# A change to a kernel

A Trainium2 kernel in raw Bass. Each change is traced through the code before it is run; then its result is given, and at the end why.

## The inputs

From the reference program:

~~~python
D_MODEL = 1024
BATCH = 1
SEQ = 1024
DEPTH = 1
DEC_BATCH = 8
DEC_SEQ = 8
PAST_LEN = 256
PAGE_SIZE = 128
D_MIX = D_MODEL
D_CONV = D_MIX // 2
CONV_W = 3
N_HEADS = 8
HEAD_DIM = (D_MIX - D_CONV) // N_HEADS
N_IDX_HEADS = 8
IDX_DIM = 64
TOPK_MAX = 256
Q_BLOCK = 128
ROPE_THETA = 10000.0
N_MEM = 256
MEM_HEADS = 4
MEM_HEAD_DIM = D_MODEL // MEM_HEADS
D_FF = 2816
EPS = 1e-6
ATTN_SCALE = HEAD_DIM ** -0.5
MEM_SCALE = MEM_HEAD_DIM ** -0.5
IDX_SCALE = (N_IDX_HEADS * IDX_DIM) ** -0.5
PROJ_SIZES = (D_CONV, D_CONV, D_CONV, N_HEADS * HEAD_DIM, N_HEADS * HEAD_DIM, N_HEADS * HEAD_DIM, N_IDX_HEADS * IDX_DIM, IDX_DIM, N_IDX_HEADS)
D_IN = 3 * D_CONV + 3 * N_HEADS * HEAD_DIM + N_IDX_HEADS * IDX_DIM + IDX_DIM + N_IDX_HEADS
kernel_name = 'hybrid_conv_dsa_memory_convffn_step'
~~~

The reference program's inputs, by name, type and shape:

~~~text
x_prompt: float32 [1, 1024, 1024]
x_sample: float32 [8, 8, 1024]
cache_k: float32 [1, 20, 128, 8, 64]
cache_v: float32 [1, 20, 128, 8, 64]
cache_idx_k: float32 [1, 20, 128, 64]
state_conv_mix: float32 [1, 8, 2, 512]
state_conv_ffn: float32 [1, 8, 2, 2816]
cache_mem_k: float32 [1, 8, 256, 4, 256]
cache_mem_v: float32 [1, 8, 256, 4, 256]
page_table: int32 [8, 2]
mem_prompt: float32 [1, 256, 1024]
g_mix: float32 [1, 1024]
w_in: float32 [1, 1024, 3656]
conv_mix_w: float32 [1, 3, 512]
q_norm_g: float32 [1, 64]
k_norm_g: float32 [1, 64]
w_out: float32 [1, 1024, 1024]
g_mem: float32 [1, 1024]
g_mem_src: float32 [1, 1024]
w_q_mem: float32 [1, 1024, 1024]
w_kv_mem: float32 [1, 1024, 2048]
mq_norm_g: float32 [1, 256]
mk_norm_g: float32 [1, 256]
w_o_mem: float32 [1, 1024, 1024]
g_ffn: float32 [1, 1024]
w_gu: float32 [1, 1024, 5632]
conv_ffn_w: float32 [1, 3, 2816]
conv_ffn_b: float32 [1, 2816]
w_down: float32 [1, 2816, 1024]
~~~

## The kernel

This version passes the check below. Parts that the changes do not touch are left out, as marked.

~~~python
from contextlib import ExitStack
import math
import numpy as np
import concourse.bass as bass
from concourse import mybir
F32 = mybir.dt.float32
F16 = mybir.dt.float16
BF16 = mybir.dt.bfloat16
I32 = mybir.dt.int32
I8 = mybir.dt.int8
ALU = mybir.AluOpType
ACT = mybir.ActivationFunctionType
AX = mybir.AxisListType
P = 128
D = 1024
KT = D // P
# ... lines 17 to 19 left out
T = SEQ + NS
NT = 9
NB = SEQ // P
# ... lines 23 to 29 left out
D_IN = 3656
# ... lines 31 to 55 left out
QB, KB, VB, QIB, KIB = 1536, 2048, 2560, 3072, 3584
def rows(j):
    return P if j < NB else NS
# ... lines 59 to 64 left out
def build(nc, io):
    ctx = ExitStack()
    with ctx:
# ... lines 68 to 93 left out
        def sem(name):
            name = on.get(name, (name, 0))[0]
            if name not in sems:
                sems[name] = ctx.enter_context(nc.semaphore(name))
            return sems[name]
        def upto(name, count):
            return on.get(name, (name, 0))[1] + count
# ... lines 101 to 126 left out
        arena = sb("arena", [P, at // 4], F32)
        def view(region, shift, shape, dt=F32, parts=P):
            size = {F32: 4, I32: 4, F16: 2, BF16: 2, I8: 1}[dt]
            n = int(np.prod(shape))
            a = (off[region] + shift) // 4
            v = arena[0:parts, a:a + n * size // 4]
            if dt != F32:
                v = v.bitcast(dt)
            if len(shape) == 2:
                v = v.rearrange("p (a b) -> p a b", a=shape[0])
            if len(shape) == 3:
                v = v.rearrange("p (a b c) -> p a b c", a=shape[0], b=shape[1])
            return v
        PS = ctx.enter_context(nc.psum_tensor("PS", [P, 8, 512], F32))
        xa_hi, xa_lo = view("XA", 0, [KT, T], F16), view("XA", KT * T * 2, [KT, T], BF16)
# ... lines 142 to 180 left out
        pT_hi = view("QI", 12288, [2, NB, P], F16)
# ... lines 182 to 185 left out
        qm_hi, qm_lo = view("XA", 0, [QM], F16), view("XA", 2 * QM, [QM], BF16)
        qm_all = view("XA", 0, [QM])
        vs_hi, vs_lo = view("QI", 0, [2, 2, DA], F16), view("QI", 4096, [2, 2, DA], BF16)
        sel = view("QI", 8704, [DEC_B * NS], F16, parts=NS)
        p_s = view("QI", 9728, [2, PAST + NS], parts=NS)
        pT_hi_s, pT_lo_s = view("QI", 12288, [2, 3 * NS], F16), view("QI", 13056, [2, 3 * NS], BF16)
        own_mask = view("KI", 3264, [PAST + NS], BF16, parts=NS)
        kt_hi = view("XA", KT * T * 2 + NC_T * T * 2, [2, 4 * PAST], F16)
        kt_lo = view("XA", KT * T * 2 + NC_T * T * 2 + 4096, [2, 4 * PAST], BF16)
        memx = view("XM", 0, [2, D])
        xm_hi, xm_lo = ([view("XM", 4096 * j + shift, [KT, P], dt) for j in range(2)] for shift, dt in ((0, F16), (2048, BF16)))
        mk_hi, mk_lo = view("XM", 0, [KT, NMEM], F16), view("XM", 4096, [KT, NMEM], BF16)
        g_src = view("SP", 0, [D])
        mraws = [view("XA", KT * T * 2 + q * T * 2, [512]) for q in range(4)]
        mtmp = turns[:, 0:16, :].rearrange("p a b -> p (a b)")
        mv0 = view("XA", NC_T * T * 2, [2, D])
        mv_hi, mv_lo = view("QI", 8192, [2, D], F16), view("QI", 12288, [2, D], BF16)
# ... lines 203 to 205 left out
        mq_hi, mq_lo = view("XA", 0, [KT, T], F16), view("XA", KT * T * 2, [KT, T], BF16)
        mlog = view("CT", 0, [2, D])
        mp_hi, mp_lo = view("CT", 8192, [2, KT, P], F16), view("CT", 12288, [2, KT, P], BF16)
        skt_hi, skt_lo = view("W", 0, [DEC_B, 512], F16), view("W", 8192, [DEC_B, 512], BF16)
# ... lines 210 to 213 left out
        svp_hi = [view("QI", 1024 * k, [2, MD], F16) for k in range(DEC_B)]
        svp_lo = [view(r, 1024 * k, [2, MD], BF16) for r in ("KI", "SQ") for k in range(4)]
        ms_rows = view("W", 45056, [2 * NS])
        sp_hi, sp_lo = view("W", 47616, [2 * NS], F16), view("W", 47872, [2 * NS], BF16)
# ... lines 218 to 220 left out
        ffn_hi = view("H", 0, [FT, T], F16)
# ... lines 222 to 226 left out
        s_hi, s_lo = token_sums(F16, 0), token_sums(BF16, 4 * 2 * TC * 2)
        fst = view("W", 2304, [2, KT, P])
# ... lines 229 to 234 left out
        fw_hi = view("W", 32768, [7, 512], F16)
# ... lines 236 to 243 left out
        dw_hi = [view("XA", 22528 * k, [FT * 256], F16) for k in range(2)]
        dw_lo = [view("XA", 11264, [FT * 256], BF16), view("W", 24832, [FT * 256], BF16)]
        res = view("H", fbase, [4, 256])
        outb = view("H", fbase + 4096, [4, 256])
        wst = [view("W", 8192 * k, [4, 512]) for k in range(2)]
# ... lines 249 to 262 stand in the diff
                return sem(self.n(what))
            def load(self, e, n):
                src, width = self.chunks[n]
                for half in range(2):
# ... lines 267 to 270 left out
                    for k, part in enumerate(parts):
                        w = part.shape[1]
                        e.dma_start(wst[half][:, :, c:c + w],
# ... lines 274 to 298 stand in the diff
        w_in, w_out = io["w_in"][0], io["w_out"][0]
        w_kv, w_q, w_o = io["w_kv_mem"][0], io["w_q_mem"][0], io["w_o_mem"][0]
        w_gu, w_down = io["w_gu"][0], io["w_down"][0]
        A_QI, A_KI, A_V, A_CONV, A_Q, A_K = 0, 1, 2, 3, 7, 8
        A = Weights("wa", [(w_in[:, a:b], b - a) for a, b in ((QIB, QIB + 512), (KIB, D_IN), (VB, VB + 512))]
# ... lines 304 to 316 stand in the diff
                self.junk = junk
                self.gain = gb if gain is None else gain
                self.name, self.tiles, self.src, self.hi, self.lo, self.ready = name, tiles, src, hi, lo, ready
# ... lines 320 to 325 left out
            def act_root(self, e, j):
                n = self.tiles[j]
                self.ready(e, j)
                b = self.bank(j)
                if self.junk is None:
                    out = PS[0:n, b:b + 2, :].rearrange("p a b -> p (a b)")
                    if j >= 2:
                        e.wait_ge(sem(self.n("lo")), upto(self.n("lo"), j - 1))
                else:
                    out = self.junk[0:n, :]
                e.activation(out, self.src(j), ACT.Square,
                             accum_out=stat[0:n, j:j + 1]).then_inc(self.s("ss"), 1)
                e.wait_ge(sem(self.n("ss")), upto(self.n("ss"), j + 1))
                e.activation(stat[0:n, 16 + j:17 + j], stat[0:n, j:j + 1], ACT.Sqrt, bias=eps[0:n, :],
                             scale=1.0 / D).then_inc(self.s("rt"), 1)
            def dve_norm(self, e, j, out):
                n = self.tiles[j]
                e.wait_ge(sem(self.n("rt")), upto(self.n("rt"), j + 1))
                e.reciprocal(stat[0:n, 32 + j:33 + j], stat[0:n, 16 + j:17 + j]).then_inc(self.s("rc"), 1)
                e.wait_ge(sem(self.n("rc")), upto(self.n("rc"), j + 1))
                e.scalar_tensor_tensor(out(j), self.src(j), stat[0:n, 32 + j:33 + j], self.gain[0:n, :],
                                       ALU.mult, ALU.mult).then_inc(self.s("xn"), 1)
            def pe_turn(self, e, j, out):
                n = self.tiles[j]
                b = self.bank(j)
                e.wait_ge(sem(self.n("xn")), upto(self.n("xn"), j + 1))
                if self.junk is not None and j >= 2:
                    e.wait_ge(sem(self.n("lo")), upto(self.n("lo"), j - 1))
                for k in range(KT):
                    t = e.transpose(PS[:, b + k // 4, (k % 4) * P:(k % 4) * P + n], out(j)[:, k * P:(k + 1) * P],
                                    ident[0:n, 0:n])
                t.then_inc(self.s("tp"), 1)
# ... lines 358 to 364 left out
            def act_hi(self, e, j):
                e.wait_ge(sem(self.n("tp")), upto(self.n("tp"), j + 1))
                t, hi, lo = self.parts(j)
                e.activation(hi, t, ACT.Copy).then_inc(self.s("hi"), 1)
            def dve_lo(self, e, j):
                e.wait_ge(sem(self.n("hi")), upto(self.n("hi"), j + 1))
                t, hi, lo = self.parts(j)
                e.tensor_tensor(lo, t, hi, ALU.subtract).then_inc(self.s("lo"), 1)
        tiles = [rows(j) for j in range(NT)]
        N1 = Norm("n1", tiles, lambda j: h[0:rows(j), j, :], xa_hi, xa_lo,
# ... lines 375 to 379 left out
        new_ki = [io["o_ikp"][0, 0], io["o_iks"][0].rearrange("b t d -> (b t) d")]
        xs = io["x_sample"].rearrange("b t d -> (b t) d")
# ... lines 382 to 388 stand in the diff
        def group(L):
            return 0 if L < NI1 else 1
# ... lines 391 to 393 left out
        def split_items(L):
            return len([k for k in range(L) if ITEMS[k][1] < NB or ITEMS[k][0] in (A_Q, A_K)])
        DOTS = [(i, hh) for i in range(2, NB) for hh in range(H)]
        ND = len(DOTS)
# ... lines 398 to 404 stand in the diff
        NA = len(ATT)
        def block_before(m):
# ... lines 407 to 426 left out
        B_KV, B_OUT, B_Q = 0, 4, 6
# ... lines 428 to 460 left out
        xparts = {j: v for (c, j), v in zip(LOUT[:NEARLY], [view("XA", KT * T * 2 + NC_T * T * 2 + 2048 * k, [512])
# ... lines 462 to 474 left out
        rx_void = view("RX", 512, [5 * P], F16)
        rx_junk = [view("KI", shift, [(i + 1) * P], I8) for i, shift in zip(RADIX[RDVE:], (2496, 576, 1472))]
        tie = view("SQ", 0, [SEQ], F16)
        tie_rank = view("SQ", 2 * SEQ, [SEQ], F16)
        xnorm = view("QI", 0, [2, D])
        xnorm2 = view("XA", KT * T * 2 + NC_T * T * 2, [2, D])
# ... lines 481 to 499 left out
        def _(e):
# ... lines 501 to 504 left out
            def turns(dst, src):
                e.dma_start(dst, src.rearrange("(j p) d -> p j d", p=P)).then_inc(sem("turns_ld"), 16)
            for j in range(NT):
                e.dma_start(h[0:rows(j), j, :], dram_rows([io["x_prompt"][0], xs], j)).then_inc(sem(f"x_ld{x_group(j)}"), 16)
                if j == 0:
                    A.load(e, 0)
# ... lines 511 to 515 left out
            A.load(e, 1)
# ... lines 517 to 523 left out
            const(st_mix[16:19, :], io["conv_mix_w"][0])
            const(st_mix[19:20, :], io["conv_mix_w"][0, 0:1, :])
            const(st_ffn[0:16, :], io["state_conv_ffn"][0].rearrange("b t d -> (b t) d"))
# ... lines 527 to 535 stand in the diff
                        src = ropeds[group(k)]
                        if c == A_K:
                            e.dma_start(dram_rows(new_k, j), src[0:n, k % 3, :]).then_inc(sem(f"s2_st{k % 3}"), 16)
# ... lines 539 to 549 stand in the diff
            e.wait_ge(sem("s2_tp"), NI1)
            for k in range(3):
                e.wait_ge(sem(f"s2_st{k}"), 16 * len([m for m in STORED if m % 3 == k and m < NI1]))
# ... lines 553 to 562 left out
            for n in range(4, 9):
                A.load(e, n)
# ... lines 565 to 586 left out
            e.wait_ge(sem("wa_lo"), 2 * len(A.chunks))
            B.load(e, 0)
            store_roped(A_K)
            B.load(e, 1)
            e.wait_ge(sem("s2_roped"), NI)
# ... lines 592 to 607 left out
            for it in range(4):
                c, j = it // 2, it % 2
                e.wait_ge(sem("mk_out"), it + 1)
                e.dma_start(io["o_mk"][0, 0, j * P:(j + 1) * P].rearrange("t h d -> t (h d)")[:, c * 512:(c + 1) * 512],
                            mraws[it]).then_inc(sem("mk_st"), 16)
            for it in range(4):
                c, j = it // 2, it % 2
                e.wait_ge(sem("mkv_ev"), 4 + it + 1)
# ... lines 616 to 638 left out
            e.wait_ge(sem("q7_mm"), upto("q7_mm", NT))
# ... lines 640 to 647 left out
            e.wait_ge(sem("q7_mm"), upto("q7_mm", 2 * NT))
# ... lines 649 to 702 left out
        def own_half(odd):
            v = qi2.rearrange("p (a two) t -> p a two t", two=2)
            return v[HD * odd:HD * (odd + 1), :, odd, :]
        def other_half(odd):
            v = qi2.rearrange("p (a two) t -> p a two t", two=2)
            return v[HD * (1 - odd):HD * (2 - odd), :, odd, :]
# ... lines 709 to 716 left out
        def chain(e, ins, name, count):
            ins.then_inc(sem(name), 1)
            count[0] += 1
            e.wait_ge(sem(name), upto(name, count[0]))
        def own_values(odd):
            r = slice(odd * HD, (odd + 1) * HD)
            return PS[r, 5, :].rearrange("p (a b two c) -> p a b two c", a=4, two=2, c=DEC_T)[:, :, :, odd, :]
        def by_pair(x, odd):
            return x[odd * HD:(odd + 1) * HD, 0:4, SEQ:T].rearrange("p a (b c) -> p a b c", c=DEC_T)
        def lin(e, out, x_hi, x_lo, wh, wl, ks, cols):
            n = len(ks)
            for q, k in enumerate(ks):
                e.matmul(out, x_hi(k)[:, cols], wh[:, q, :], start=(q == 0), stop=False)
                e.matmul(out, x_lo(k)[:, cols], wh[:, q, :], start=False, stop=False)
                mm = e.matmul(out, x_hi(k)[:, cols], wl[:, q, :], start=False, stop=(q == n - 1))
            return mm
        def tcols(j):
            return slice(j * P, j * P + rows(j))
        @block.tensor
        def _(e):
            e.wait_ge(sem("first"), 16 * FIRSTS)
            def turn_item(L):
                c, j = ITEMS[L]
                n = rows(j)
                e.wait_ge(sem("s2_roped"), L + 1)
                if L >= 2:
                    e.wait_ge(sem("s2_te"), L - 1)
                    e.wait_ge(sem("s2_lo"), split_items(L - 1))
                for p in range(1 if c == A_KI else 4):
                    t = e.transpose(PS[:, 2 + L % 2, p * P:p * P + n],
                                    ropeds[group(L)][0:n, L % 3, p * P:(p + 1) * P], ident[0:n, 0:n])
                t.then_inc(sem("s2_tp"), 1)
# ... lines 749 to 757 left out
            def project_item(L):
                c, j = ITEMS[L]
                w = A.chunks[c][1]
                if L == 0:
                    out = PS[0:rows(j), out_bank(L), 0:w]
                    for half in range(2):
                        e.wait_ge(sem("wa_hi"), half + 1)
                        for k in range(4 * half, 4 * half + 4):
                            e.matmul(out, xa_hi[:, k, tcols(j)], A.high(c)[:, k, :], start=(k == 0), stop=False)
                            e.matmul(out, xa_lo[:, k, tcols(j)], A.high(c)[:, k, :], start=False, stop=False)
                    for half in range(2):
                        e.wait_ge(sem("wa_lo"), half + 1)
                        for k in range(4 * half, 4 * half + 4):
                            mm = e.matmul(out, xa_hi[:, k, tcols(j)], A.low(c)[:, k, :], start=False, stop=(k == KT - 1))
                    mm.then_inc(sem("s2_mm"), 1)
                    return
                if j == 0:
                    A.ready(e, c)
# ... lines 776 to 795 stand in the diff
                t = e.transpose(PS[:, 7, f * 20:f * 20 + 20], st_ffn[:, f * P:(f + 1) * P], ident[0:20, 0:20])
            t.then_inc(sem("st_tp"), 1)
# ... lines 798 to 817 stand in the diff
                n = (i + 1) * P
                for a in range(0, n, 512):
                    b = min(n, a + 512)
# ... lines 821 to 824 left out
                for step in range(values_upto(m - 1), values_upto(m)):
                    value_step(step // KT, step % KT)
            e.wait_ge(sem("idx_ld"), upto("idx_ld", 16 * 2 * DEC_B * NPG))
            e.wait_ge(sem("v_ev"), NT)
# ... lines 829 to 832 left out
            e.wait_ge(sem("s3_relu"), ND)
# ... lines 834 to 848 left out
            for x, item in enumerate(L4):
# ... lines 850 to 852 left out
                c = A_CONV + f
                if t == 0 and g == 0:
                    A.ready(e, c)
                t0, tn = token_chunks()[t]
                for k in range(KT):
                    wh, wl = (w[c % 2][:, k, g * P:(g + 1) * P] for w in (w_hi, w_lo))
                    xh, xl = xa_hi[:, k, t0:t0 + tn], xa_lo[:, k, t0:t0 + tn]
                    out = PS[:, x % 8, 0:tn]
                    e.matmul(out, wh, xh, start=(k == 0), stop=False)
                    e.matmul(out, wh, xl, start=False, stop=False)
                    mm = e.matmul(out, wl, xh, start=False, stop=(k == KT - 1))
                mm.then_inc(sem("s4_mm"), 1)
            for L in range(NI1, NI + TURN_LAG):
                if L == NI1 + 11:
                    NM.pe_turn(e, 0, lambda j: memx[:, j, :])
                if L == NI1 + 17:
                    e.wait_ge(sem("nm_lo"), upto("nm_lo", 1))
                    NM.pe_turn(e, 1, lambda j: memx[:, j, :])
# ... lines 871 to 877 left out
                if L < NI:
                    project_item(L)
                if L - TURN_LAG >= NI1:
                    turn_item(L - TURN_LAG)
# ... lines 882 to 928 left out
            def memory_part(it, first, end):
                c, j = it // 2, it % 2
                if first == 0:
                    if j == 0:
                        B.ready(e, B_KV + c)
                    if it == 1:
                        e.wait_ge(sem("mixst_ev"), 1)
                    if it >= 2:
                        e.wait_ge(sem("mkv_ev"), it - 1)
                out, wh, wl = PS[:, 6 + it % 2, :], B.high(c), B.low(c)
                for k in range(first, end):
                    e.matmul(out, xm_hi[j][:, k, :], wh[:, k, :], start=(k == 0), stop=False)
                    e.matmul(out, xm_lo[j][:, k, :], wh[:, k, :], start=False, stop=False)
                    mm = e.matmul(out, xm_hi[j][:, k, :], wl[:, k, :], start=False, stop=(k == KT - 1))
                if end == KT:
                    mm.then_inc(sem("mkv_mm"), 1)
# ... lines 945 to 1026 left out
            def output_part(t):
                L, k0 = t // 4, t % 4 * 2
                j = LOUT[L][1]
                out, wh, wl = PS[0:rows(j), 2 + L % 2, :], B.high(B_OUT), B.low(B_OUT)
# ... lines 1031 to 1042 left out
                if k0 == KT - 2:
                    mm.then_inc(sem("l6_mm"), 1)
# ... lines 1045 to 1058 left out
            for L in range(NEARLY, len(LOUT) + 2):
                if L < len(LOUT):
# ... lines 1061 to 1067 left out
                    mm.then_inc(sem("l6_mm"), 1)
# ... lines 1069 to 1095 left out
            for L in range(len(L6) + 2):
                if L < len(L6):
# ... lines 1098 to 1104 left out
                    mm.then_inc(sem("q7_mm"), 1)
# ... lines 1106 to 1285 left out
            for c in range(4):
                wh = dw_hi[c % 2].rearrange("p (k n) -> p k n", n=256)
                wl = dw_lo[c % 2].rearrange("p (k n) -> p k n", n=256)
                for j in range(NT):
# ... lines 1290 to 1295 left out
                    for k in range(FT):
# ... lines 1297 to 1304 left out
                        e.matmul(out, ffn_hi[:, k, tcols(j)], wh[:, k, :], start=(k == 0), stop=False)
                        e.matmul(out, ffn_lo[:, k, tcols(j)], wh[:, k, :], start=False, stop=False)
                        mm = e.matmul(out, ffn_hi[:, k, tcols(j)], wl[:, k, :], start=False, stop=(k == FT - 1))
# ... lines 1308 to 1315 left out
        def _(e):
# ... lines 1317 to 1320 left out
            N1.act_root(e, 0)
            A.split_hi(e, 0)
            def item_hi(q):
                c, j = ITEMS[q]
                n = rows(j)
                bank = PS[:, 2 + q % 2, :].rearrange("p (a b) -> p a b", b=P)[:, :, 0:n]
                e.wait_ge(sem("s2_tp"), q + 1)
                if c in (A_Q, A_K) and j == NB:
                    copy({A_Q: qs_hi, A_K: ks_hi}[c][:, :, :], bank, "s2_te")
                elif c in (A_Q, A_K):
                    copy({A_Q: q_hi, A_K: k_hi}[c][:, :, tcols(j)], bank, "s2_te")
                elif j == NB:
                    copy(kiT_s[:, :] if c == A_KI else qiT_s[:, :, :], bank[:, 0, :] if c == A_KI else bank, "s2_te")
                elif c == A_KI:
                    copy(ki_hi[:, tcols(j)], bank[:, 0, :], "s2_te")
                else:
                    e.activation(own_half(0)[:, :, tcols(j)], bank[0:HD], ACT.Copy)
                    copy(own_half(1)[:, :, tcols(j)], bank[HD:P], "s2_te")
            def item_square(L):
                n = rows(ITEMS[L][1])
                e.wait_ge(sem("s2_mm"), L + 1)
# ... lines 1342 to 1344 left out
            def item_root(L):
                n, c0 = rows(ITEMS[L][1]), H * (L % 2)
# ... lines 1347 to 1358 left out
            def sign_step():
# ... lines 1360 to 1362 left out
                for a in range(RDVE, NR):
                    i = RADIX[a]
                    n = (i + 1) * P
                    kw = dict(bias=rx_cand[:, a:a + 1]) if steps[0] else {}
                    x = e.activation(rx_junk[a - RDVE][:, 0:n], work[:, topk_cols(i):topk_cols(i) + n], ACT.Sign,
# ... lines 1368 to 1390 stand in the diff
            def value_out(j):
                n = rows(j)
                e.wait_ge(sem("v_mm"), j + 1)
# ... lines 1394 to 1397 left out
                copy(v_hi[0:n, j, :], PS[0:n, 4 + j % 4, :], "v_ev")
            for m in range(ND):
                for j in range(value_done(m - 2), value_done(m - 1)):
                    value_out(j)
                if m == 8:
                    A.split_hi(e, A_CONV)
# ... lines 1404 to 1409 left out
            for j in range(value_done(ND - 2), NT):
# ... lines 1411 to 1417 left out
            for x, item in enumerate(L4):
# ... lines 1419 to 1423 left out
                e.wait_ge(sem("s4_mm"), x + 1)
                copy((cb_s, cc_s, ch_s)[g][:, t0:t0 + tn], PS[:, x % 8, 0:tn], "s4_ev")
                if t == 0 and g == 0:
                    A.split_hi(e, A_CONV + f + 1)
                if (t, g) in ((0, 2), (1, 1)):
                    sign_step()
                if t == 2 and g == 2:
# ... lines 1431 to 1442 left out
                    e.wait_ge(sem("s3_acc"), ND)
                    copy(ct_hi[:, f, :], ch_s[:, 0:T], "conv_hi")
            sign_step()
            for L in range(NI1 + 2, NI + TURN_LAG):
                if L < NI:
                    item_square(L)
                if L == NI1 + 3:
                    A.split_hi(e, A_K)
                if L == NI1 + NT + 2:
                    e.wait_ge(sem("s2_mm"), NI1 + NT)
                    B.split_hi(e, 0)
                if L in (NI1 + 4, NI1 + 5):
                    e.wait_ge(sem("s4_ev"), len(L4))
                    NM.act_root(e, L - NI1 - 4)
                if L in (NI1 + 11, NI1 + 18):
                    NM.act_hi(e, int(L == NI1 + 18))
                if L - NI in (0, 1):
                    page_out(0, L - NI)
                if L - TURN_LAG >= NI1:
                    item_hi(L - TURN_LAG)
# ... lines 1463 to 1468 left out
            def memory_out(it):
                c, j = it // 2, it % 2
                e.wait_ge(sem("mkv_mm"), it + 1)
                if c < 2:
                    if it >= 1:
                        e.wait_ge(sem("mk_ss"), it)
                    for a in range(2):
                        x = e.activation(mtmp[:, a * MD:(a + 1) * MD], PS[:, 6 + it % 2, a * MD:(a + 1) * MD], ACT.Square,
                                         accum_out=stat[:, 64 + 2 * it + a:65 + 2 * it + a])
                    x.then_inc(sem("mk_ss"), 1)
                copy(mraws[it][:, :] if c < 2 else mv0[:, j, (c - 2) * 512:(c - 1) * 512], PS[:, 6 + it % 2, :],
# ... lines 1480 to 1495 left out
            for b in range(DEC_B + 1):
# ... lines 1497 to 1500 left out
                if b == 0:
                    e.wait_ge(sem("s2_mm"), NI)
# ... lines 1503 to 1582 left out
            for L in range(len(L6) + 2):
                if L < len(L6):
                    n = rows(L6[L][1])
                    e.wait_ge(sem("q7_mm"), upto("q7_mm", L + 1))
# ... lines 1587 to 1599 left out
                if L == len(L6) + 2 - DEC_B:
                    e.wait_ge(sem("wb_lo"), upto("wb_lo", 2 * len(B.chunks)))
# ... lines 1602 to 1786 left out
        def _(e):
# ... lines 1788 to 1792 left out
            def head_norm(L, n, v, heads, width, gain, tmp, s_ss, s_rt, last):
                vh = v.rearrange("p (a d) -> p a d", d=width)
                link(e.tensor_tensor(tmp[0:n, :], v, v, ALU.mult))
                e.tensor_reduce(stat[0:n, 64:64 + heads], tmp[0:n, :].rearrange("p (a d) -> p a d", d=width), AX.X,
# ... lines 1797 to 1799 left out
                link(e.tensor_tensor(vh, vh, stat[0:n, 80:80 + heads][:, :, None].broadcast_to([n, heads, width]),
                                     ALU.mult))
                e.tensor_tensor(vh, vh, gain[:, None, :].broadcast_to([n, heads, width]), ALU.mult
                                ).then_inc(sem(last), 1)
            def item_squares(L):
                n, c0 = rows(ITEMS[L][1]), 48 + H * (L % 2)
# ... lines 1806 to 1810 left out
            def memory_norm(it):
                if it == 0:
                    e.wait_ge(sem("mk_rt"), upto("mk_rt", 4))
                    link(e.reciprocal(stat[:, 80:88], stat[:, 72:80]))
                for a in range(2):
                    v, r = mraws[it][:, a * MD:(a + 1) * MD], stat[:, 80 + 2 * it + a:81 + 2 * it + a]
                    x = e.scalar_tensor_tensor(v, v, r, mqkg[:, 1, :], ALU.mult, ALU.mult)
                x.then_inc(sem("mk_out"), 1)
            def item_gain(L):
                c, j = ITEMS[L]
# ... lines 1821 to 1823 left out
                if L >= NI1 + 3:
                    e.wait_ge(sem("s2_roped"), L - 2)
                e.tensor_tensor(raws[1][0:n, L % 3, :].rearrange("p (a d) -> p a d", d=HD),
                                PS[0:n, out_bank(L), :].rearrange("p (a d) -> p a d", d=HD),
                                qkg[0:n, int(c == A_K), :][:, None, :].broadcast_to([n, H, HD]), ALU.mult
                                ).then_inc(sem("s2_gn"), 1)
            def item_norm(L):
                n, c0 = rows(ITEMS[L][1]), 64 + H * (L % 2)
# ... lines 1832 to 1839 left out
            def project_item(L):
                c, j = ITEMS[L]
                n = rows(j)
                raw, rope1, rope2, roped = (v[group(L)] for v in (raws, rope1s, rope2s, ropeds))
                e.wait_ge(sem("s2_raw"), L + 1)
                groups = 1 if c == A_KI else H
                w = groups * HD
                r = raw[0:n, L % 3, 0:w].rearrange("p (a d) -> p a d", d=32)
                rr = raw[0:n, L % 3, 0:w].rearrange("p (a two d) -> p a two d", two=2, d=32)
                t2 = rope2[0:n, 0:w].rearrange("p (a two d) -> p a two d", two=2, d=32)
                cs = cos_t[0:n, j, :][:, None, :].broadcast_to([n, 2 * groups, 32])
                sn = sin_t[0:n, j, :][:, None, :].broadcast_to([n, groups, 32])
                e.tensor_tensor(rope1[0:n, 0:w].rearrange("p (a d) -> p a d", d=32), r, cs, ALU.mult)
                e.scalar_tensor_tensor(t2[:, :, 0, :], rr[:, :, 1, :], -1.0, sn, ALU.mult, ALU.mult)
                link(e.tensor_tensor(t2[:, :, 1, :], rr[:, :, 0, :], sn, ALU.mult))
                if L >= 3:
                    e.wait_ge(sem("s2_tp"), L - 2)
                if stores_of_slot(L):
                    e.wait_ge(sem(f"s2_st{L % 3}"), 16 * stores_of_slot(L))
                if c == A_KI:
                    link(e.tensor_scalar(iwt[0:n, j, :], raw[0:n, L % 3, HD:HD + H], IDX_SCALE, None, ALU.mult))
                    link(e.tensor_tensor(roped[0:n, L % 3, HD:2 * HD], rope1[0:n, 0:w], rope2[0:n, 0:w], ALU.add))
                e.tensor_tensor(roped[0:n, L % 3, 0:w], rope1[0:n, 0:w], rope2[0:n, 0:w], ALU.add
                                ).then_inc(sem("s2_roped"), 1)
                e.wait_ge(sem("s2_roped"), L + 1)
            def item_lo(L):
                c, j = ITEMS[L]
                if j == NB and c not in (A_Q, A_K):
                    return
                bank = PS[:, 2 + L % 2, :].rearrange("p (a b) -> p a b", b=P)
                e.wait_ge(sem("s2_te"), L + 1)
                if j == NB:
                    hi, lo = {A_Q: (qs_hi, qs_lo), A_K: (ks_hi, ks_lo)}[c]
                    e.tensor_tensor(lo[:, :, :], bank[:, :, 0:NS], hi[:, :, :], ALU.subtract).then_inc(sem("s2_lo"), 1)
                elif c in (A_Q, A_K):
                    hi, lo = {A_Q: (q_hi, q_lo), A_K: (k_hi, k_lo)}[c]
                    e.tensor_tensor(lo[:, :, tcols(j)], bank, hi[:, :, tcols(j)], ALU.subtract
                                    ).then_inc(sem("s2_lo"), 1)
                elif c == A_KI:
                    e.tensor_tensor(ki_lo[:, tcols(j)], bank[:, 0, :], ki_hi[:, tcols(j)], ALU.subtract
                                    ).then_inc(sem("s2_lo"), 1)
                else:
                    for odd in range(2):
# ... lines 1883 to 1899 stand in the diff
                            c_tt[:, :].rearrange("p (a b) -> p a b", b=DEC_T),
                            iwt[0:NS, NB, :][:, :, None].broadcast_to([NS, H, DEC_T]), ALU.mult
                            ).then_inc(sem("w_sel"), 1)
# ... lines 1903 to 1906 left out
            for m in range(ND):
# ... lines 1908 to 2098 left out
            e.tensor_tensor(by_pair(xa_lo, 1), own_values(1), by_pair(xa_hi, 1), ALU.subtract).then_inc(sem("sa_lo"), 1)
# ... lines 2100 to 2104 left out
            def early_output(L):
                j = LOUT[L][1]
                v = xparts[j][0:rows(j), :]
                e.wait_ge(sem("l6_mm"), L + 1)
                e.wait_ge(sem("xp_ld"), upto("xp_ld", 16 * (NEARLY - 1 if j > 1 else NEARLY)))
                e.tensor_tensor(v, PS[0:rows(j), 2 + L % 2, :], v, ALU.add).then_inc(sem("l6_ev"), 1)
            for m in range(NA + 4):
# ... lines 2112 to 2146 left out
                if m >= 4 and ATT[m - 4][1] == H - 1:
# ... lines 2148 to 2150 left out
                    e.tensor_tensor(xa_lo[:, 0:4, tcols(i)], PS[:, 4 + u % 3, :].rearrange("p (a b) -> p a b", b=P),
                                    xa_hi[:, 0:4, tcols(i)], ALU.subtract).then_inc(sem("at_ulo"), 1)
# ... lines 2153 to 2156 left out
            for L in range(NEARLY, len(LOUT) + 2):
                if L < len(LOUT):
                    c, j = LOUT[L]
                    n = rows(j)
                    e.wait_ge(sem("l6_mm"), L + 1)
# ... lines 2162 to 2175 left out
            for L in range(len(L6) + 2):
# ... lines 2177 to 2180 left out
                if L >= 2:
                    c, j = L6[L - 2]
                    e.wait_ge(sem("q7_te"), upto("q7_te", L - 1))
                    e.tensor_tensor(mq_lo[:, 4 * c:4 * c + 4, tcols(j)],
                                    PS[:, 4 + L % 2, :].rearrange("p (a b) -> p a b", b=P)[:, :, 0:rows(j)],
                                    mq_hi[:, 4 * c:4 * c + 4, tcols(j)], ALU.subtract).then_inc(sem("q7_lo"), 1)
                if L >= len(L6) + 2 - DEC_B:
                    memory_keys_lo(L - (len(L6) + 2 - DEC_B))
            for j in range(NB + 2):
# ... lines 2190 to 2229 left out
                if j >= 2:
                    q = j - 2
                    e.wait_ge(sem("ma_hi"), upto("ma_hi", q + 1))
                    e.tensor_tensor(xb_lo[:, :, tcols(q)], PS[:, 4:6, :].rearrange("p a (c q) -> p (a c) q", q=P),
                                    xb_hi[:, :, tcols(q)], ALU.subtract).then_inc(sem("ma_lo"), 1)
# ... lines 2235 to 2276 left out
            def norm(n):
                if n >= 2:
                    e.wait_ge(sem("n3_tp"), upto("n3_tp", n - 1))
                N3.dve_norm(e, n, lambda n: xnorm[0:N3.tiles[n], n % 2, :])
# ... lines 2281 to 2351 left out
            for n in range(4 * NT):
# ... lines 2353 to 2355 left out
                if n >= 4:
                    e.wait_ge(sem(f"y_st{n % 4}"), upto(f"y_st{n % 4}", 16 * (n // 4)))
                e.tensor_tensor(outb[0:r, n % 4, :], PS[0:r, 6 + n % 2, 0:256], res[0:r, n % 4, :], ALU.add
# ... lines 2359 to 2366 stand in the diff
                    e.tensor_copy(out(hh)[r, :, hh * DEC_T:(hh + 1) * DEC_T],
                                  src[r, hh // 2, :].rearrange("p (b c) -> p b c", c=DEC_T)
                                  ).then_inc(sem(name), 1)
# ... lines 2370 to 2382 left out
            last_of = {f: max(x for x, it in enumerate(L4) if it[0] == f) for f in range(NC_T)}
            A.split_lo(e, A_CONV)
            for j in range(NT):
                n = rows(j)
                e.wait_ge(sem("v_ev"), j + 1)
                e.tensor_tensor(v_lo[0:n, j, :], v_f32[0:n, j % 2, :], v_hi[0:n, j, :], ALU.subtract
                                ).then_inc(sem("v_lo"), 1)
            for f in range(NC_T):
                A.split_lo(e, A_CONV + f + 1)
# ... lines 2392 to 2407 left out
            for L in range(NI1, NI):
                c, j = ITEMS[L]
                n = rows(j)
                if L in (NI1 + 4, NI1 + 6):
                    A.split_lo(e, A_K, [int(L == NI1 + 6)])
                if L in (NI1 + NT + 3, NI1 + NT + 5):
                    B.split_lo(e, 0, [int(L == NI1 + NT + 5)])
                if L == NI - 1:
                    e.wait_ge(sem("s2_mm"), NI)
# ... lines 2417 to 2433 left out
                e.tensor_tensor(out[:, :, 1, :], t1[:, :, 1, :], t2[:, :, 1, :], ALU.add
                                ).then_inc(sem("s2_roped"), 1)
                e.wait_ge(sem("s2_roped"), L + 1)
            def masked_blocks(v, odd):
                r = v[odd * HD:(odd + 1) * HD, odd * DEC_T:odd * DEC_T + 4 * (DEC_B * NS + 16)]
# ... lines 2439 to 2442 left out
            for odd in range(2):
                for out, src in ((qm_hi, qs_hi), (qm_lo, qs_lo)):
                    e.tensor_copy(masked_blocks(out, odd), src[odd * HD:(odd + 1) * HD, :, :].rearrange(
                        "p a (b c) -> p a b c", c=DEC_T)).then_inc(sem("q_ht"), 1)
            for b in range(DEC_B):
# ... lines 2448 to 2451 left out
                if b in (0, 2, 4):
                    B.split_lo(e, b // 2 + 1)
# ... lines 2454 to 2560 left out
~~~

## The check

Each version is built for the chip and then run in the instruction-level simulator with its race detector on. The run must end, and the outputs must be finite and agree with the reference within bounds. A version can fail by a data race, a semaphore race, a deadlock, NaN or inf, wrong values, a read of memory that it has not written, or a refusal by the build. The simulator fills memory that was never written with NaN and refuses most reads of bytes that still belong to an earlier tile.

## Change 1, to the kernel above

~~~diff
--- before.py
+++ after.py
@@ -249,14 +249,14 @@
         w_hi = [view("W", 16384 + 8192 * k, [KT, 512], F16) for k in range(2)]
         w_lo = [view("W", 32768 + 8192 * k, [KT, 512], BF16) for k in range(2)]
         class Weights:
-            def __init__(self, name, chunks, used, odd=0):
-                self.name, self.chunks, self.used, self.odd = name, chunks, used, odd
+            def __init__(self, name, chunks, used, odd=99, own=None):
+                self.name, self.chunks, self.used, self.odd, self.own = name, chunks, used, odd, own or {}
             def slot(self, n):
-                return (n + (n < self.odd)) % 2
+                return (n + (n >= self.odd)) % 2
             def high(self, n):
-                return w_hi[self.slot(n)][:, :, 0:self.chunks[n][1]]
+                return self.own[n][0] if n in self.own else w_hi[self.slot(n)][:, :, 0:self.chunks[n][1]]
             def low(self, n):
-                return w_lo[self.slot(n)][:, :, 0:self.chunks[n][1]]
+                return self.own[n][1] if n in self.own else w_lo[self.slot(n)][:, :, 0:self.chunks[n][1]]
             def n(self, what):
                 return f"{self.name}_{what}"
             def s(self, what):
@@ -274,25 +274,25 @@
                                     part.rearrange("(k p) n -> p k n", p=P)[:, 4 * half:4 * half + 4, :]
                                     ).then_inc(self.s(f"ld{half}"), 16)
                         c += w
-            def split_hi(self, e, n):
+            def split_hi(self, e, n, halves=(0, 1)):
                 if n >= len(self.chunks):
                     return
                 src, width = self.chunks[n]
                 loads = sum(len(c[0]) if isinstance(c[0], list) else 1 for c in self.chunks[:n + 1])
-                if n >= 2:
-                    name, count = self.used(n - 2)
-                    e.wait_ge(sem(name), upto(name, count))
-                for half in range(2):
+                before = self.used(n - 2) if n >= 2 else None
+                if before:
+                    e.wait_ge(sem(before[0]), upto(*before))
+                for half in halves:
                     e.wait_ge(sem(self.n(f"ld{half}")), upto(self.n(f"ld{half}"), 16 * loads))
-                    e.activation(w_hi[self.slot(n)][:, 4 * half:4 * half + 4, 0:width], wst[half][:, :, 0:width],
+                    e.activation(self.high(n)[:, 4 * half:4 * half + 4, :], wst[half][:, :, 0:width],
                                  ACT.Copy).then_inc(self.s("hi"), 1)
             def split_lo(self, e, n, halves=(0, 1)):
                 src, width = self.chunks[n]
                 for half in halves:
                     e.wait_ge(sem(self.n("hi")), upto(self.n("hi"), 2 * n + half + 1))
                     for k in range(4):
-                        x = e.tensor_tensor(w_lo[self.slot(n)][:, 4 * half + k, 0:width], wst[half][:, k, 0:width],
-                                            w_hi[self.slot(n)][:, 4 * half + k, 0:width], ALU.subtract)
+                        x = e.tensor_tensor(self.low(n)[:, 4 * half + k, :], wst[half][:, k, 0:width],
+                                            self.high(n)[:, 4 * half + k, :], ALU.subtract)
                     x.then_inc(self.s("lo"), 1)
             def ready(self, e, n):
                 e.wait_ge(sem(self.n("lo")), upto(self.n("lo"), 2 * (n + 1)))
@@ -304,13 +304,13 @@
                     + [([w_in[:, g * DC + f * P:g * DC + (f + 1) * P] for g in range(3)], 3 * P)
                        for f in range(NC_T)]
                     + [(w_in[:, a:a + 512], 512) for a in (QB, KB)],
-                    lambda n: ("s2_mm", NT * (n + 1)) if n < 2 else ("v_mm", NT) if n == 2 else
-                    ("s4_mm", NT * (n - 2)) if n < 7 else ("s2_mm", NT * (n - 4)))
+                    lambda n: None if n == 0 else ("s2_mm", NI1) if n == 1 else ("v_mm", NT) if n == 2 else
+                    ("s4_mm", NT * (n - 2)) if n < 7 else ("s2_mm", NT * (n - 4)), odd=2,
+                    own={1: (view("XM", 0, [KT, D_IN - KIB], F16), view("XM", 2048, [KT, D_IN - KIB], BF16))})
         B = Weights("wb", [(w_kv[:, c * 512:c * 512 + 512], 512) for c in range(4)]
                     + [(w_out[:, c * 512:c * 512 + 512], 512) for c in range(2)]
                     + [(w_q[:, c * 512:c * 512 + 512], 512) for c in range(2)],
-                    lambda n: ("mkv_mm", 2 * (n + 1) if n < 2 else 8) if n < 4 else ("l6_mm", NT * (n - 3)) if n < 6 else ("q7_mm", NT * (n - 5)),
-                    odd=4)
+                    lambda n: ("mkv_mm", 2 * (n + 1) if n < 2 else 8) if n < 4 else ("l6_mm", NT * (n - 3)) if n < 6 else ("q7_mm", NT * (n - 5)))
         C = Weights("wc", [(w_o[:, c * 512:c * 512 + 512], 512) for c in range(2)], None)
         class Norm:
             def __init__(self, name, tiles, src, hi, lo, ready, junk=None, gain=None):
@@ -382,7 +382,8 @@
         ys = io["o_ys"].rearrange("b t d -> (b t) d")
         def dram_rows(pair, j):
             return pair[0][j * P:(j + 1) * P, :] if j < NB else pair[1]
-        ITEMS = [(c, j) for c in (A_QI, A_KI, A_Q, A_K) for j in range(NT)]
+        ITEMS = [(A_QI, 0)] + [it for j in range(1, NT) for it in ((A_QI, j), (A_KI, j - 1))] + [(A_KI, NT - 1)]
+        ITEMS += [(c, j) for c in (A_Q, A_K) for j in range(NT)]
         NI = len(ITEMS)
         NI1 = 2 * NT
         STORED = [k for k, (c, j) in enumerate(ITEMS) if c in (A_KI, A_K)]
@@ -398,7 +399,7 @@
         L4 = [(f, t, g) for f in range(NC_T) for t in range(3) for g in range(3)]
         VSTEPS = NT * KT
         def values_upto(m):
-            return VSTEPS * max(0, m + 1) // ND
+            return KT + (VSTEPS - KT) * (m + 1) // ND if m >= -1 else 0
         def value_done(m):
             return values_upto(m) // KT
         ATT = [(i, hh) for i in reversed(range(NB)) for hh in range(H)]
@@ -527,9 +528,9 @@
             const(st_ffn[16:19, :], io["conv_ffn_w"][0])
             const(st_ffn[19:20, :], io["conv_ffn_b"])
             const(pts[:, :], io["page_table"].rearrange("a b -> (a b)")[None, :])
-            def store_roped(c):
+            def store_roped(c, js=range(NT)):
                 for k in STORED:
-                    if ITEMS[k][0] == c:
+                    if ITEMS[k][0] == c and ITEMS[k][1] in js:
                         j = ITEMS[k][1]
                         n = rows(j)
                         e.wait_ge(sem("s2_roped"), k + 1)
@@ -539,11 +540,12 @@
                         else:
                             e.dma_start(dram_rows(new_ki, j), src[0:n, k % 3, 0:HD]).then_inc(sem(f"s2_st{k % 3}"), 16)
             A.load(e, 2)
+            store_roped(A_KI, range(NB - 1))
             e.wait_ge(sem("n1_lo"), NT)
             e.dma_start(sum_h[:, :, :], io["c_sum"]).then_inc(sem("selc"), 16)
             e.dma_start(c_tt[:, :], io["c_tt"]).then_inc(sem("selc"), 16)
             e.dma_start(c_bb[:, :], io["c_bb"]).then_inc(sem("selc"), 16)
-            store_roped(A_KI)
+            store_roped(A_KI, range(NB - 1, NT))
             A.load(e, 3)
             e.wait_ge(sem("const"), 16 * CONSTS)
             pages = [e.value_load(pts[0:1, n:n + 1], min_val=0, max_val=N_POOL - 1) for n in range(DEC_B * NPG)]
@@ -776,20 +778,38 @@
                 mm = lin(e, PS[0:rows(j), out_bank(L), 0:w], lambda k: xa_hi[:, k, :], lambda k: xa_lo[:, k, :],
                          A.high(c), A.low(c), range(KT), tcols(j))
                 mm.then_inc(sem("s2_mm"), 1)
-            for step in range(NI1 + 4):
-                if 1 <= step <= NT:
-                    N1.pe_turn(e, step - 1, lambda j: h[0:rows(j), j, :])
-                L = step - 2
-                if 0 <= L < NI1:
-                    if L < NT:
-                        e.wait_ge(sem("n1_lo"), L + 1)
+            def value_step(j, k):
+                if k == 0 and j == 0:
+                    A.ready(e, A_V)
+                if k == 0 and j == 2:
+                    e.wait_ge(sem("st_ev"), 2)
+                if k == 0 and j >= 4:
+                    e.wait_ge(sem("v_ev"), j - 3)
+                out = PS[0:rows(j), 4 + j % 4, :]
+                wh, wl = A.high(A_V)[:, k, :], A.low(A_V)[:, k, :]
+                e.matmul(out, xa_hi[:, k, tcols(j)], wh, start=(k == 0), stop=False)
+                e.matmul(out, xa_lo[:, k, tcols(j)], wh, start=False, stop=False)
+                mm = e.matmul(out, xa_hi[:, k, tcols(j)], wl, start=False, stop=(k == KT - 1))
+                if k == KT - 1:
+                    mm.then_inc(sem("v_mm"), 1)
+            N1.pe_turn(e, 0, lambda j: h[0:rows(j), j, :])
+            for L in range(NI1 + 2):
+                if L < NI1:
+                    c, j = ITEMS[L]
+                    if c == A_QI:
+                        if j + 1 < NT:
+                            N1.pe_turn(e, j + 1, lambda j: h[0:rows(j), j, :])
+                        e.wait_ge(sem("n1_lo"), j + 1)
                     if L >= 2:
                         e.wait_ge(sem("s2_raw"), L - 1)
                     project_item(L)
-                if step >= 4:
-                    turn_item(step - 4)
+                if L >= 2:
+                    turn_item(L - 2)
+                if L == NI1 - 1:
+                    e.wait_ge(sem("n1_lo"), NT)
+                    for k in range(KT):
+                        value_step(0, k)
             e.wait_ge(sem("const"), 16 * CONSTS)
-            e.wait_ge(sem("n1_lo"), NT)
             for f in range(NC_T):
                 e.transpose(PS[:, 6, f * 20:f * 20 + 20], st_mix[:, f * P:(f + 1) * P], ident[0:20, 0:20])
             for f in range(FT):
@@ -798,20 +818,6 @@
             e.wait_ge(sem("s2_raw"), NI1)
             e.wait_ge(sem("s2_te"), NI1)
             e.wait_ge(sem("s2_lo"), split_items(NI1))
-            def value_step(j, k):
-                if k == 0 and j == 0:
-                    A.ready(e, A_V)
-                if k == 0 and j == 2:
-                    e.wait_ge(sem("st_ev"), 2)
-                if k == 0 and j >= 4:
-                    e.wait_ge(sem("v_ev"), j - 3)
-                out = PS[0:rows(j), 4 + j % 4, :]
-                wh, wl = w_hi[A_V % 2][:, k, :], w_lo[A_V % 2][:, k, :]
-                e.matmul(out, xa_hi[:, k, tcols(j)], wh, start=(k == 0), stop=False)
-                e.matmul(out, xa_lo[:, k, tcols(j)], wh, start=False, stop=False)
-                mm = e.matmul(out, xa_hi[:, k, tcols(j)], wl, start=False, stop=(k == KT - 1))
-                if k == KT - 1:
-                    mm.then_inc(sem("v_mm"), 1)
             for m, (i, hh) in enumerate(DOTS):
                 if m >= 2:
                     e.wait_ge(sem("s3_relu"), m - 1)
@@ -1368,23 +1374,26 @@
                                      accum_out=rx_sum[:, a:a + 1], **kw)
                 x.then_inc(sem("rx_sum"), 1)
                 steps[0] += 1
-            for step in range(1, NI1 + 4):
-                if step < NT:
-                    N1.act_root(e, step)
-                if step <= NT:
-                    N1.act_hi(e, step - 1)
-                L = step - 2
-                if 0 <= L < NI1:
+            N1.act_root(e, 1)
+            N1.act_hi(e, 0)
+            for L in range(NI1 + 2):
+                if L < NI1:
                     c, j = ITEMS[L]
+                    if c == A_QI and j + 2 < NT:
+                        N1.act_root(e, j + 2)
+                    if c == A_QI and j + 1 < NT:
+                        N1.act_hi(e, j + 1)
                     n, w = rows(j), A.chunks[c][1]
                     e.wait_ge(sem("s2_mm"), L + 1)
                     if L >= 3:
                         e.wait_ge(sem("s2_roped"), L - 2)
                     copy(raws[0][0:n, L % 3, 0:w], PS[0:n, L % 2, 0:w], "s2_raw")
-                    if j == 0:
-                        A.split_hi(e, c + 1)
-                if step >= 4:
-                    item_hi(step - 4)
+                    if L == 0:
+                        A.split_hi(e, A_KI)
+                    if L in (5, 8):
+                        A.split_hi(e, A_V, [int(L == 8)])
+                if L >= 2:
+                    item_hi(L - 2)
             e.wait_ge(sem("st_tp"), 1)
             copy(mix_sw[:, :, :].rearrange("p a b -> p (a b)"), PS[:, 6, 0:NC_T * 20], "st_ev")
             copy(ffn_sw[:, :, :].rearrange("p a b -> p (a b)"), PS[:, 7, 0:FT * 20], "st_ev")
@@ -1883,17 +1892,21 @@
                         x = e.tensor_tensor(other_half(odd)[:, :, tcols(j)], bank[HD * odd:HD * (odd + 1)],
                                             own_half(odd)[:, :, tcols(j)], ALU.subtract)
                     x.then_inc(sem("s2_lo"), 1)
-            for step in range(NI1 + 5):
-                if step < NT:
-                    N1.dve_norm(e, step, lambda j: h[0:rows(j), j, :])
-                if 1 <= step <= NT:
-                    N1.dve_lo(e, step - 1)
-                if step == 3:
-                    e.wait_ge(sem("turns_ld"), 32)
-                if 3 <= step < NI1 + 3:
-                    project_item(step - 3)
-                if step >= 5:
-                    item_lo(step - 5)
+            for j in range(3):
+                N1.dve_norm(e, j, lambda j: h[0:rows(j), j, :])
+                if j >= 1:
+                    N1.dve_lo(e, j - 1)
+            e.wait_ge(sem("turns_ld"), 32)
+            for L in range(NI1 + 2):
+                if L < NI1:
+                    c, j = ITEMS[L]
+                    if c == A_QI and j + 3 < NT:
+                        N1.dve_norm(e, j + 3, lambda j: h[0:rows(j), j, :])
+                    if c == A_QI and j + 2 < NT:
+                        N1.dve_lo(e, j + 2)
+                    project_item(L)
+                if L >= 2:
+                    item_lo(L - 2)
             e.wait_ge(sem("const"), 16 * CONSTS)
             e.wait_ge(sem("selc"), 48)
             e.tensor_tensor(w_sel[:, :].rearrange("p (a b) -> p a b", b=DEC_T),
@@ -2359,8 +2372,15 @@
                                 ).then_inc(sem("down_ev"), 1)
         @block.gpsimd
         def _(e):
-            for n in range(3):
-                A.split_lo(e, n)
+            A.split_lo(e, A_QI)
+            A.split_lo(e, A_KI)
+            for half in range(2):
+                e.wait_ge(sem("wa_hi"), 2 * A_V + half + 1)
+                for k in range(4):
+                    e.wait_ge(sem("s2_roped"), 7 + 4 * half + k)
+                    x = e.tensor_tensor(A.low(A_V)[:, 4 * half + k, :], wst[half][:, k, :],
+                                        A.high(A_V)[:, 4 * half + k, :], ALU.subtract)
+                x.then_inc(sem("wa_lo"), 1)
             def by_head(out, src, name):
                 for hh in range(H):
                     r = slice((hh % 2) * HD, (hh % 2 + 1) * HD)
~~~

### Trace

1. Hunks in order.
 - `Weights`: `slot` becomes `(n + (n >= self.odd)) % 2`, and `own` lets a chunk have its own buffers. `split_hi` takes `halves`, and `used` may return None. Both splits write through `high`/`low`.
 - `A`: a new `used`, `odd=2`, and chunk 1 in region XM. `B`: `odd=4` dropped.
 - `ITEMS`: QI and KI items interleaved. `values_upto`: KT steps placed ahead of the dots.
 - DMA queue: KI stores in two calls.
 - PE, ACT, DVE: the first phase is driven by L, with `value_step(0, k)` at L=17 and chunk 2 split at L=5 and 8.
 - GpSimd: chunk 2's low half is paced by `s2_roped`.

2. Slots of `A`. Before, `odd=0` gave `n % 2`: chunk 2 slot 0, chunk 3 slot 1, chunk 4 slot 0. Now chunk 0 is slot 0, chunk 1 is XM, and from n=2 the slot is `(n + 1) % 2`. That puts 2 in slot 1, 3 in 0, 4 in 1, 5 in 0, 6 in 1, 7 in 0 and 8 in 1.

3. Slots of `B`. Before, chunks 0 to 3 used `(n+1) % 2`; now they use `n % 2`, and chunks 4 to 7 stay as they were. The handover from `A` is B 0 into slot 0, last held by chunk 7. ACT waits `s2_mm` NI1 + NT before `B.split_hi(e, 0)`, and that count ends chunk 7's items. This closes.

4. Chunk 1's new buffers. The width is 3656 - 3584 = 72, so F16 takes 8*72*2 = 1152 bytes, at 0 and at 2048; the two do not overlap. Writers are `split_hi` and `split_lo` through `high`/`low`; the reader is `lin` after `A.ready(e, c)` at j=0. The DMA that loads `memx` into XM is in lines left out, so its ordering against the last KI read cannot be judged.

5. Item order. Index 0 is (QI,0), (QI,j) is 2j-1, and (KI,j) is 2j+2 for j up to 7, with (KI,8) at 17. That makes 18 = NI1 items. Do the engines lock? Start: ACT runs root 0, root 1, hi 0. At L=0 it runs root 2; DVE gives `n1_lo` 1 in its prelude (norm 1, lo 0). DVE norm 2 takes root 2, and lo 1 takes hi 1 from ACT L=0. PE L=0 does turn 1 and project 0.

6. Next trips. DVE L=0 needs root 3 and hi 2, both at ACT L=1, which needs turn 2 at PE L=1 (norm 2 done). DVE L=1 needs root 4 and hi 3 at ACT L=3. ACT L=2 first runs `item_hi(0)`, which needs `s2_roped` 1 from DVE L=0. DVE L=3 needs ACT L=5. ACT L=4 needs turn_item(2), hence `s2_roped` 3 (DVE L=2) and `s2_lo` 1 (`item_lo(0)`, also DVE L=2). The lead stays one QI item; no cycle shows.

7. Chunk 2 and value step 0. GpSimd waits `s2_roped` 7 to 14 and then gives `wa_lo` 6. PE needs it at L=17, when 14 items can be roped without that trip. The KI stores for j 0 to 6 end at item 14, and DVE reaches all of N1's low parts by L=11, so the `n1_lo` wait between the two store calls blocks nothing. The value's bank 4 is written after `n1_lo` NT, so the norm's use of it is over.

8. `values_upto(-2)` is 0 and `values_upto(-1)` is 8. The loop at m=0 therefore starts at step 8, after the eight steps taken early, and m=ND-1 gives 72. The counts agree.

9. Who names a weight slot without `slot`? The hunk for `value_step` replaces `w_hi[A_V % 2]` by `A.high(A_V)`. The conv projection on PE is in no hunk and still reads `wh, wl = (w[c % 2][:, k, g * P:(g + 1) * P] for w in (w_hi, w_lo))` with `c = A_CONV + f`. For f=0, c=3, so it reads slot 1. Step 2 places chunk 3 in slot 0. Slot 1 then holds chunk 2, the V weights.

10. Does anything make this harmless? `A.ready(e, 3)` waits for chunk 3's low halves, which are in slot 0. The product at x=0 uses V columns instead of conv columns: finite and wrong. For f=1, c=4 reads slot 0 while chunk 4 is in slot 1; every f from 0 to 3 is off by one slot.

11. The overwrite. ACT at x=0 waits `s4_mm` 1, copies, and at `t == 0 and g == 0` runs `A.split_hi(e, A_CONV + f + 1)`, chunk 4. Its `used(2)` is `("v_mm", NT)`, already met before the L4 phase, and the load wait concerns only `wst`. It then writes `w_hi[1]`, columns 0:384. On PE, items x=1 to 8 (f=0) still read `w_hi[1]` columns `g * P:(g + 1) * P`. Nothing printed makes ACT wait beyond `s4_mm` 1, and PE's next `A.ready` comes at f=1. Lines 850 to 852 are unseen; a bank-reuse wait on `s4_ev` there would order PE after ACT's copies, but it would not hold ACT's write behind PE's reads of x=1 and later. GpSimd's `split_lo` of chunk 4 meets `w_lo[1]` in the same way.

12. The next chunk repeats it: chunk 5 goes to slot 0 after `used(3)` = `s4_mm` 9, while f=1 (x=9 to 17) reads slot 0. The engines have their own streams and meet only through semaphores, as the Trainium skill's big-picture page says, so these accesses are unordered.

13. Any earlier fault? Chunk 3's `split_hi` at m=8 writes slot 0 after `s2_mm` NI1, beyond chunk 0's last read, while V reads slot 1. That closes.

14. Weighing: the conv read of `w[c % 2]` disagrees with the new slot rule. It would give wrong values, but the unordered write of chunk 4 over bytes that PE reads is on every schedule and is met as soon as L4 begins, before outputs are compared. Forecast: a data race on `w_hi[1]`, with wrong conv values behind it.

Verdict before the run: it fails with a data race (chance of passing: 3 in 100).

### Result

The version failed with a data race.

~~~text
RaceCondition: Single-core race (core 0)
WRITE(arena) without proper synchronization with prior op READ(arena) which is PE instruction #1010, but this WRITE is only synchronized with PE instructions through #1008.
Prior Instruction I-2157 :  PE Matmult out=[dt.float32@PS_set+512:[[4096, 128], [1, 512]]] in=[dt.bfloat16@arena_set+8704:[[106784, 128], [1, 512]], dt.float16@arena_set+85248:[[106784, 128], [1, 128]]] start_tensor_calc=False stop_tensor_calc=False tile_size=(128, 128) tile_position=(0, 0) 
Current Instruction I-16472 : ACT Activation wait:S[wa_ld0]>=144 out=[dt.float16@arena_set+85120:[[106784, 128], [512, 4], [1, 384]]] in=[dt.float32@arena_set+36416:[[53392, 128], [512, 4], [1, 384]], 0, 1, 0] func=ActivationFunctionType.Copy  update:S[wa_hi]++1
  Fil
~~~

## Trying a fix

Steps 9 and 11 found this. `S[wa_ld0]>=144` is chunk 4's `split_hi`, writing from 85120; PE #1010 reads 85248, 128 further, so g=1, k=0, with bank 1 as its output: x=1. The conv read has to take its slot from `A.high(c)` and `A.low(c)`.

~~~diff
--- before.py
+++ after.py
@@ -862,5 +862,5 @@
                 t0, tn = token_chunks()[t]
                 for k in range(KT):
-                    wh, wl = (w[c % 2][:, k, g * P:(g + 1) * P] for w in (w_hi, w_lo))
+                    wh, wl = (w[:, k, g * P:(g + 1) * P] for w in (A.high(c), A.low(c)))
                     xh, xl = xa_hi[:, k, t0:t0 + tn], xa_lo[:, k, t0:t0 + tn]
                     out = PS[:, x % 8, 0:tn]
~~~

Chunk 3 is then read from slot 0 while chunk 4 fills slot 1, free since `v_mm` NT; chunk 5 enters slot 0 after `s4_mm` 9, the end of f=0, and later chunks keep that distance. The 384-column view covers all three groups. No wait or count changes. What remains is the reload of XM, and the swapped slots of `B` in later code that the race hid; both rest partly on left-out lines; the printed counts cover them. Chance of passing: 88 in 100.

The patched version passed the check.

The run confirms that the one-line patch cures the fault in the simulator; the patched version was not run on a chip. It adds no order, leaves no overlap out and keeps the whole change. No other printed line computes its own slot for these chunks. The forecast's "the printed counts cover them" is too wide: the reload of XM and some uses of `B`'s slots rest on left-out lines, and the pass, not a printed count, settles them for this check.

## Why change 1 failed

The rule that decides the case, reader and writer of a chunk name one slot, comes from the code. Before the change `odd=0` made `slot(n)` equal `n % 2`, so chunk 3 lay in slot 1, where PE read it, and chunk 4 went to slot 0. `used(n - 2)` protects only the slot's earlier holder; here `v_mm` NT guards the V reads and no conv read. A chip would be harmed too: engines meet only through semaphores, and even without overlap the first conv product would use V's columns (no version was run on a chip).

The trace in hindsight. Steps 9 and 11 decided it, and both hold. Step 11 left lines 850 to 852 open; the message shows that nothing there ordered the write behind the read. The clean run of the patched version settles, for the simulator, steps 5 to 8 and step 4's doubt about the unseen `memx` load into XM. The run stopped at the race, before it compared the wrong conv values of step 10 and before the second overwrite of step 12; the patched version has neither, since f=1 then reads slot 1 while chunk 5 enters slot 0 after `s4_mm` 9.

To carry over. When a change alters the rule that maps a chunk to a buffer slot, search the unchanged code for every reader that computes the slot itself, and compare the slot it names with the new rule for every chunk that it reads.
